# A change to a kernel

A Trainium2 kernel in raw Bass. Each change is traced through the code before it is run; then its result is given, and at the end why.

## The inputs

From the reference program:

~~~python
D_MODEL = 1024
BATCH = 1
SEQ = 256
DEPTH = 1
CHUNK = 64
Q_BLOCK = 2 * CHUNK
HEAD_DIM = 64
CONV_CH = 256
CONV_W = 3
SB_HEADS = 6
FOX_HEADS = 6
SB_DIM = SB_HEADS * HEAD_DIM
FOX_DIM = FOX_HEADS * HEAD_DIM
D_MIX = CONV_CH + SB_DIM + FOX_DIM
D_IN = 3 * CONV_CH + 3 * SB_DIM + 3 * FOX_DIM + FOX_HEADS
N_MOD = 6
N_EXPERTS = 32
TOP_K = 4
D_EXPERT = D_MODEL
SWIGLU_ALPHA = 1.702
SWIGLU_LIMIT = 7.0
EPS = 1e-6
DEPTH_2 = 2
CTX_LEN = 256
GRID_W = 64
NA_HEADS = 6
NA_WIN_ROWS = 8
NA_WIN_COLS = 16
GLA_HEADS = 4
GLA_DK = 32
GLA_DV = 64
GLA_RANK = 16
GLA_GATE_NORM = 16.0
GLA_CHUNK = 64
GQA_Q_HEADS = 6
GQA_KV_HEADS = 2
GQA_REP = GQA_Q_HEADS // GQA_KV_HEADS
Q_BLOCK_2 = 128
ROPE_THETA = 10000.0
ROPE_AXIS_PAIRS = HEAD_DIM // 4
FFN_HIDDEN = ((8 * D_MODEL + 3 * 256 - 1) // (3 * 256)) * 256
NA_W = NA_HEADS * HEAD_DIM
GLA_KW = GLA_HEADS * GLA_DK
GLA_VW = GLA_HEADS * GLA_DV
GQA_QW = GQA_Q_HEADS * HEAD_DIM
GQA_KVW = GQA_KV_HEADS * HEAD_DIM
LN_EPS = 1e-5
def setup_inputs(seed=0):
    out = dict(first_inputs(seed))
    for name, value in second_inputs(seed + 1).items():
        if name != "x":
            out[name + "_2"] = value
    return out
def setup_inputs(seed=0):
    import zlib
    import numpy as np
    out = dict(_drawn_inputs(seed))
    spreads = {}
    factors = {'sb_q_g': 5.863,
     'sb_k_g': 6.691,
     'fox_q_g': 6.221,
     'fox_k_g': 4.97,
     'router_b': 3.468,
     'b_mlp1': 8.0,
     'b_mlp2': 8.0,
     'ctx_2': 4.228,
     'b_ada_2': 5.556,
     'na_rpb_2': 64.0,
     'gla_wa2_2': 6.472,
     'gla_ba_2': 45.082,
     'gla_norm_w_2': 8.0,
     'gqa_qnorm_w_2': 8.0,
     'gqa_knorm_w_2': 8.0}
    for name, (base, spread) in spreads.items():
        noise = np.random.default_rng([zlib.crc32(name.encode()), seed]).standard_normal(out[name].shape)
        drawn = base * np.exp(spread * noise) if base else spread * noise
        out[name] = jnp.asarray(drawn.astype(out[name].dtype))
    for name, factor in factors.items():
        out[name] = (out[name] * factor).astype(out[name].dtype)
    return out
~~~

## The kernel

This version passes the check below. Parts that the changes do not touch are left out, as marked.

~~~python
from contextlib import ExitStack, contextmanager
import numpy as np
import concourse.bass as bass
from concourse import mybir
F32 = mybir.dt.float32
F32R = mybir.dt.float32r
U32 = mybir.dt.uint32
I32 = mybir.dt.int32
ALU = mybir.AluOpType
ACT = mybir.ActivationFunctionType
AX_X = mybir.AxisListType.X
P = 128
D = 1024
KC = D // P
S = 256
HD = 64
HEADS = 6
CONV = 256
EXPERTS = 32
# ... lines 20 to 22 left out
LAYERS = 2
GH, GDK, GDV = 4, 32, 64
# ... lines 25 to 30 stand in the diff
EPS_RMS = 1e-6
EPS_LN = 1e-5
ALPHA = (2.0 * LAYERS) ** 0.25
# ... lines 34 to 39 stand in the diff
CW = 256
MODS = 6 * D // CW
# ... lines 42 to 48 left out
def shape_tables():
    i = np.arange(P)
    f = np.float32
    t = {
# ... lines 53 to 55 left out
        "ones": np.ones((P, 256), f),
        "fold": (i[:, None] % 32 == np.arange(2)[None, :]).astype(f),
        "halves": (i[:, None] // 64 == i[None, :] // 64).astype(f),
# ... lines 59 to 68 stand in the diff
    strict = i[None, :] < i[:, None]
    t["causal"] = np.concatenate([z, np.where(causal, 0, NEG)], 1).astype(f)
    t["strictneg"] = np.concatenate([z, np.where(strict, 0, NEG)], 1).astype(f)
# ... lines 72 to 95 left out
    return np.concatenate(list(t.values()), axis=1)
def pack(parts):
    at, where = 0, {}
# ... lines 99 to 101 left out
    return np.ascontiguousarray(np.concatenate(list(parts.values()), axis=1)), where
# ... lines 103 to 142 left out
        self.sem, self.base, self.count = sem, 0, 0
    def one(self):
        self.count += 1
        return 1
    def at(self, n):
        return self.base + n
class Builder:
    def __init__(self, nc, dram, where):
        self.nc, self.dram, self.where = nc, dram, where
        self.ctx = ExitStack()
        self.counters = []
        self.names = {}
    def sb(self, name, shape, dt=F32, ctx=None):
        self.names[name] = self.names.get(name, 0) + 1
        if self.names[name] > 1:
            name += f"_{self.names[name]}"
        return (ctx or self.ctx).enter_context(self.nc.sbuf_tensor(name, shape, dt))
    def counter(self, name):
        s = Counter(self.ctx.enter_context(self.nc.semaphore(name)))
        self.counters.append(s)
        return s
# ... lines 164 to 170 left out
        at, n = self.where[name]
        return self.vecs[:, at:at + n]
    def tab(self, name):
        at, n = self.twhere[name]
        return self.tables[:, at:at + n]
    def allocate(self):
        nc = self.nc
        self.bank = [self.ctx.enter_context(nc.psum_tensor(f"bank{i}", [P, 512], F32)) for i in range(8)]
        self.ring = self.sb("ring", [P, SLOTS, KC, CW])
        self.landed = [self.ctx.enter_context(nc.semaphore(f"landed{i}")) for i in range(SLOTS)]
# ... lines 181 to 188 left out
        self.pe_ready = self.counter("pe_ready")
        self.dve_ready = self.counter("dve_ready")
# ... lines 191 to 236 left out
        self.n_moe = len(plan)
# ... lines 238 to 257 left out
        self.free_at = []
# ... lines 259 to 261 left out
    def refill(self, sp, chunks):
        end = min(self.next_issue + chunks, self.issue_end)
        for n in range(self.next_issue, end):
            if n >= SLOTS:
                counter, value = self.free_at[n - SLOTS]
# ... lines 267 to 270 left out
    def plan_use(self, groups, whole=()):
        v, split, first = self.sums_ready.count, self.lo_ready.count, self.next_use
# ... lines 273 to 282 left out
    def plan_side(self, sides, bias, nv):
# ... lines 284 to 286 left out
        first = self.next_use
# ... lines 288 to 291 left out
        return dict(first=first, x0=x0, chunks=x1 - x0, bias=bias, nv=nv)
# ... lines 293 to 306 left out
    def side_step(self, pe, side, step):
        x, quarter = step // 4, step % 4
        nv, n = side["nv"], side["first"] + x
        w, landed = self.slot(n)
# ... lines 311 to 321 left out
        pe.wait_ge(self.rows_taken.sem, self.rows_taken.at(side["chunks"]))
        self.side_turn(side, side["chunks"] - 1).then_inc(self.rows_turned.sem, self.rows_turned.one())
# ... lines 324 to 334 left out
    def slot(self, n):
# ... lines 336 to 339 left out
    def split_high(self, act, bufs, first, x):
        depth = bufs[0].shape[1]
        kn, width = self.shape[first + x]
        src, landed = self.slot(first + x)
# ... lines 344 to 348 left out
    def split_low(self, dve, bufs, first, x, nth):
        depth = bufs[0].shape[1]
        kn, width = self.shape[first + x]
        src, _ = self.slot(first + x)
# ... lines 353 to 363 left out
            def _(sp):
                self.load(sp, self.vecs[:, :], self.dram["vecs"])
                self.load(sp, self.tables[:, :], self.dram["tables"])
                self.load(sp, self.res[:, :, 0:S], self.dram["x"])
                self.load(sp, self.res[:, :, S:2 * S], self.dram["ctx"])
                self.refill(sp, SLOTS)
                sp.wait_ge(self.loaded, self.n_loaded)
    def modulation(self, bias, chunks):
        nc = self.nc
        nv, c, pair = 1, self.cond[:, :, 0:1], self.cond_pair[:, :, 0:2]
        src, src_pair = (self.vec(x).rearrange("p (k v) -> p k v", k=KC) for x in ("c", "cc"))
        out = self.bank[7][:, 0:48 * nv].rearrange("p (i v) -> p i v", v=nv)
        n = self.plan_use([1] * chunks, whole=range(chunks))
        with ExitStack() as ctx, self.stage() as block:
            line = self.sb("mod_line", [P, chunks * CW], ctx=ctx)
            @block.gpsimd
            def _(pool):
                nc.gpsimd.memset(self.cond[:, :, :], 0.0).then_inc(self.pool_ready.sem, self.pool_ready.one())
                nc.gpsimd.memset(self.cond_pair[:, :, :], 0.0).then_inc(self.pool_ready.sem, self.pool_ready.one())
            @block.scalar
            def _(act):
                act.wait_ge(self.pool_ready.sem, self.pool_ready.at(2))
                nc.scalar.activation(c, src, ACT.Sigmoid).then_inc(self.act_ready.sem, self.act_ready.one())
                nc.scalar.activation(pair, src_pair, ACT.Sigmoid).then_inc(self.act_ready.sem, self.act_ready.one())
                for i in range(chunks):
                    act.wait_ge(self.sums_ready.sem, self.sums_ready.at(i + 1))
                    nc.scalar.copy(line[:, i * CW:(i + 1) * CW], self.bank[i % 4][:, 0:CW])\
                        .then_inc(self.sums_taken.sem, self.sums_taken.one())
            @block.vector
            def _(dve):
                dve.wait_ge(self.act_ready.sem, self.act_ready.at(1))
                nc.vector.tensor_tensor(c, c, src, ALU.mult).then_inc(self.dve_ready.sem, self.dve_ready.one())
                dve.wait_ge(self.act_ready.sem, self.act_ready.at(2))
                nc.vector.tensor_tensor(pair, pair, src_pair, ALU.mult)
                dve.wait_ge(self.pe_ready.sem, self.pe_ready.at(1))
# ... lines 399 to 402 left out
            def _(pe):
                pe.wait_ge(self.dve_ready.sem, self.dve_ready.at(1))
                for i in range(chunks + 1):
                    if i < chunks:
                        w, landed = self.slot(n + i)
                        pe.wait_ge(self.landed[(n + i) % SLOTS], landed)
# ... lines 409 to 416 left out
                mm.then_inc(self.pe_ready.sem, self.pe_ready.one())
# ... lines 418 to 428 stand in the diff
                    nc.vector.tensor_tensor(self.h[:, k, S:2 * S], self.res[:, k, 0:S],
# ... lines 430 to 434 left out
                dve.wait_ge(self.pe_ready.sem, self.pe_ready.at(1))
# ... lines 436 to 443 left out
            def _(pe):
                for k in range(KC):
                    pe.wait_ge(self.dve_ready.sem, self.dve_ready.at(k + 1))
                    mm = nc.tensor.matmul(total, self.tab("ones")[:, 0:P], self.h[:, k, S:2 * S],
                                          start=(k == 0), stop=(k == KC - 1))
                mm.then_inc(self.pe_ready.sem, self.pe_ready.one())
# ... lines 450 to 472 left out
    def project(self, layout, width, tok, feat):
        nc = self.nc
        tokens = lambda part: part[3] if len(part) > 3 else width
        tiles = lambda part: tokens(part) // P if part[1] == "tok" else 1
        chunks = len(layout)
# ... lines 478 to 489 left out
        with ExitStack() as ctx, self.stage() as block:
# ... lines 491 to 493 left out
            def _(pe):
                at = -1
                for g, (i, (c0, c1), kind, place, t, n_tok) in enumerate(groups()):
                    if i != at:
# ... lines 498 to 501 left out
                        else:
                            w, landed = self.slot(n + i)
# ... lines 504 to 540 left out
            def _(dve):
                for i in nth:
                    self.split_low(dve, bufs, n, i, nth[i])
                    if i == 0:
                        self.input_low(dve, x, width)
            @block.sync
            def _(sp):
                self.refill(sp, chunks)
# ... lines 549 to 558 left out
                        mm = nc.tensor.transpose(self.bank[g % 8][0:rows, P * b:P * b + P], src, self.tab("ident"))
                    mm.then_inc(self.pe_ready.sem, self.pe_ready.one())
            @block.scalar
            def _(act):
                for g in range(0, len(jobs), 2):
                    sources, rows, dst = jobs[g]
                    act.wait_ge(self.pe_ready.sem, self.pe_ready.at(g + 1))
                    nc.scalar.copy(dst, self.bank[g % 8][0:rows, 0:P * len(sources)])\
                        .then_inc(self.act_ready.sem, self.act_ready.one())
            @block.vector
            def _(dve):
                for g in range(1, len(jobs), 2):
                    sources, rows, dst = jobs[g]
                    dve.wait_ge(self.pe_ready.sem, self.pe_ready.at(g + 1))
                    nc.vector.tensor_copy(dst, self.bank[g % 8][0:rows, 0:P * len(sources)])\
                        .then_inc(self.dve_ready.sem, self.dve_ready.one())
    def attention(self, units, name, side=None):
        nc = self.nc
        count = len(units)
        ident = self.tab("ident")
# ... lines 579 to 626 left out
                def _(sp):
                    self.refill(sp, side["chunks"])
# ... lines 629 to 731 left out
            def _(act):
                for i in range(4):
                    self.split_high(act, bufs, n, i)
                    if i == 0:
                        self.input_high(act, x, width)
# ... lines 737 to 755 left out
            def _(sp):
                self.refill(sp, 4)
    def first_block(self):
# ... lines 759 to 761 left out
        with ExitStack() as ctx:
# ... lines 763 to 791 left out
            self.transposes([([ytok[:, t, P * (2 * i + c):P * (2 * i + c) + P] for c in range(2) for t in range(2)], P,
# ... lines 793 to 799 stand in the diff
        sq = self.sb("b1_sq", [P, 768], ctx=ctx)
# ... lines 801 to 804 left out
        side = self.plan_side(SIDES1["conv"], "b_ada", 1)
# ... lines 806 to 809 left out
        with self.stage() as block:
            @block.gpsimd
            def _(pool):
# ... lines 813 to 829 left out
                pool.wait_ge(self.pe_ready.sem, self.pe_ready.at(1))
# ... lines 831 to 834 left out
            def _(sp):
                self.refill(sp, side["chunks"])
# ... lines 837 to 925 left out
    def group_norm(self):
        nc = self.nc
        with ExitStack() as ctx, self.stage() as block:
# ... lines 929 to 947 left out
            def _(pe):
                for c in range(4):
                    pe.wait_ge(self.dve_ready.sem, self.dve_ready.at(c + 1))
                    nc.tensor.matmul(self.bank[c][:, :], self.tab("halves"),
                                                       sq[:, 2 * c:2 * c + 2, :], start=True, stop=True)\
                                                           .then_inc(self.pe_ready.sem, self.pe_ready.one())
# ... lines 954 to 962 left out
    def experts(self):
        with ExitStack() as ctx:
# ... lines 965 to 967 left out
            self.item_place = self.sb("moe_item_place", [P, 2, ITEMW], ctx=ctx)
            self.item_gate = self.sb("moe_item_gate", [P, 2, ITEMW], ctx=ctx)
            self.item_row = self.sb("moe_item_row", [P, ITEMW], ctx=ctx)
# ... lines 971 to 979 stand in the diff
        top = self.sb("rt_top", [P, 2, 8], ctx=ctx)
# ... lines 981 to 986 left out
        chosen = self.sb("rt_chosen", [P, 2, EXPERTS], ctx=ctx)
        chosen_t = self.sb("rt_chosen_t", [EXPERTS, S], ctx=ctx)
        place_t = self.sb("rt_place_t", [EXPERTS, S], ctx=ctx)
# ... lines 990 to 995 stand in the diff
        raw = self.bank[0][:, 0:2 * EXPERTS].rearrange("p (t e) -> p t e", e=EXPERTS)
# ... lines 997 to 1002 stand in the diff
        items = self.tab("iota")[0:EXPERTS, :]
        upto, ones = self.tab("upto"), self.tab("ones")
        pieces = [(t, half) for t in range(2) for half in range(2)]
        side = self.plan_side((0, FRONT2), "b_ada0", 2)
        with self.stage() as block:
            @block.sync
# ... lines 1009 to 1014 stand in the diff
                for t in range(2):
# ... lines 1016 to 1018 left out
                mm.then_inc(self.pe_ready.sem, self.pe_ready.one())
# ... lines 1020 to 1029 left out
                    mm = nc.tensor.transpose(self.bank[1][0:EXPERTS, P * t:P * t + P], comb[:, t, :], self.tab("ident"))
                mm.then_inc(self.pe_ready.sem, self.pe_ready.one())
                pe.wait_ge(self.dve_ready.sem, self.dve_ready.at(3))
                nc.tensor.matmul(among[:, 0:P], chosen[:, 0, :], upto, start=True, stop=True)
# ... lines 1034 to 1047 stand in the diff
                    nc.tensor.matmul(tables[:, 0, t, 0:ITEMW], ones[0:EXPERTS, 0:P], less[:, :], start=False, stop=True)
                    nc.tensor.matmul(tables[:, 1, t, 0:ITEMW], comb_t[:, c], owns[:, :], start=True, stop=True)
                nc.tensor.matmul(ids, self.tab("line")[0:EXPERTS, :], owns[:, :], start=True, stop=True)
                nc.tensor.matmul(used, ones[0:EXPERTS, 0:1], owns[:, :], start=True, stop=True)
                nc.tensor.matmul(first_rows, self.tab("line4")[0:EXPERTS, :], owns[:, :], start=True, stop=True)\
                    .then_inc(self.pe_ready.sem, self.pe_ready.one())
# ... lines 1054 to 1057 left out
            def _(dve):
# ... lines 1059 to 1061 left out
                dve.wait_ge(self.pe_ready.sem, self.pe_ready.at(1))
# ... lines 1063 to 1095 left out
                dve.wait_ge(self.pe_ready.sem, self.pe_ready.at(2))
                nc.vector.tensor_scalar(chosen_t[:, :], self.bank[1][0:EXPERTS, 0:S], 0.0, None, ALU.is_gt)\
# ... lines 1098 to 1125 stand in the diff
                nc.vector.reduce_sum(pairs[:, :], used.rearrange("p (i two) -> p two i", two=2)[:, 0, :], AX_X)\
                    .then_inc(step.sem, step.one())
# ... lines 1128 to 1144 left out
    def mixture(self, comb_t, b2, ctx):
# ... lines 1146 to 1155 stand in the diff
        y = self.sb("moe_y", [PAIR, D], ctx=ctx)
        back = self.sb("moe_back", [PAIR, S], ctx=ctx)
        sel = self.sb("moe_sel", [P, 2, PAIR], ctx=ctx)
# ... lines 1159 to 1165 stand in the diff
        halves_done = self.counter("moe_halves_done")
# ... lines 1167 to 1173 stand in the diff
            @block.tensor
            def _(pe):
# ... lines 1176 to 1183 left out
                def free(i, at):
                    pe.wait_ge(turned_taken.sem, i * products + (4 + at))
                def turn_hidden(i, q, half):
                    pe.wait_ge(hidden.sem, i * 4 + (q + 1))
                    for j in range(2):
# ... lines 1189 to 1195 stand in the diff
                            pe.wait_ge(landed[j % slots], i * 32 + 16 * (j // slots + 1))
# ... lines 1197 to 1212 stand in the diff
                                         skip_group_check=True)
                for d in range(KC):
                    mm = nc.tensor.matmul(acc(d), b2[:, P * d:P * d + P], comb_t[:, :], start=(d % 2 == 0), stop=False,
                                          skip_group_check=True)
                    if d < slots // 2:
                        mm.then_inc(halves_done.sem, 1)
                pe.wait_ge(sel_ready.sem, 1)
                for g in range(4):
# ... lines 1221 to 1235 stand in the diff
                    for g in range(4):
# ... lines 1237 to 1239 left out
                    for t in range(2):
                        mm = nc.tensor.transpose(misc(1)[:, P * t:P * t + P], gated[:, t, :], ident)
# ... lines 1242 to 1253 stand in the diff
                def take(dst, half):
# ... lines 1255 to 1262 left out
                with act.Fori(0, n) as i:
                    sigmoid(i, 0)
                    for q in range(3):
                        sigmoid(i, q + 1)
                        act.wait_ge(turned.sem, i * products + (4 + q + 1))
                        take(hid[:, 2 * q:2 * q + 2, :], q % 2)
                    for g in range(4):
                        act.wait_ge(turned.sem, i * products + (4 + 3 + g + 1))
                        take(x[:, 2 * g:2 * g + 2, :], 1 - g % 2)
                    act.wait_ge(turned.sem, i * products + (4 + 8))
                    take(back[:, :].rearrange("p (k c) -> p k c", k=2), 1)
                    act.wait_ge(turned.sem, i * products + (4 + 9))
                    take(hid[:, 6:8, :], 0)
                    for c in range(2):
                        act.wait_ge(halves_done.sem, i * 12 + (6 + 8 + 2 * c + 2))
                        nc.scalar.copy(y[:, 512 * c:512 * c + 512], out[4 + c][:, :]).then_inc(y_taken.sem, 1)
# ... lines 1279 to 1306 stand in the diff
                        dve.wait_ge(halves_done.sem, i * 12 + (6 + 2 * q + 2))
                        nc.vector.tensor_scalar(g, u[:, 0, :], SWIGLU_LIMIT, None, ALU.min).then_inc(glus.sem, 1)
# ... lines 1309 to 1338 stand in the diff
            def _(dve):
                for d in range(KC):
                    nc.vector.scalar_tensor_tensor(self.res[:, d, 0:S], acc(d), self.mod[:, 5, d, 0:1],
                                                   self.res[:, d, 0:S], ALU.mult, ALU.add)
# ... lines 1343 to 1367 left out
                    mm = nc.tensor.matmul(total, self.tab("ones")[:, 0:P], self.res[:, k, 0:width],
                                          start=(k == 0), stop=(k == KC - 1))
# ... lines 1370 to 1372 left out
                    mm = nc.tensor.matmul(spread, self.tab("ones")[:, 0:P], self.h[:, k, 0:width],
                                          start=(k == 0), stop=(k == KC - 1))
# ... lines 1375 to 1407 left out
    def feed_forward(self, width, vectors):
        nc = self.nc
        fp = FC // PARTS
        with ExitStack() as ctx:
            hid = [self.sb(f"ff_hid_{part}", [P, fp, width], F32R, ctx=ctx) for part in ("hi", "lo")]
# ... lines 1413 to 1473 left out
                    def _(sp):
                        self.refill(sp, fp)
# ... lines 1476 to 1491 left out
                    def _(act):
                        for m in range(at + 1, min(at + outs + 1, total)):
                            self.split_high(act, bufs, n, m)
# ... lines 1495 to 1508 left out
                    def _(sp):
                        self.refill(sp, outs)
# ... lines 1511 to 1514 left out
            def _(sp):
                self.load(sp, bias[:, :, :, :], self.dram["na_bias"][l])
                sp.wait_ge(self.loaded, self.n_loaded)
            @block.vector
            def _(dve):
                dve.wait_ge(self.loaded, self.n_loaded)
                mask = self.tab("colneg").unsqueeze(1).to_broadcast([P, HEADS * 4, 64])
                for t in range(2):
                    v = bias[:, t, :, :].rearrange("p h (r c) -> p (h r) c", c=64)
                    nc.vector.tensor_tensor(v, v, mask, ALU.add)
    def linear_and_norms(self, tok, vz, tiles, asking, l):
        nc = self.nc
        side = self.plan_side(SIDES[l]["norms"], f"b_ada{l}", 2)
# ... lines 1528 to 1543 left out
            def _(pe):
                for step in range(4 * side["chunks"]):
                    self.side_step(pe, side, step)
                self.side_last(pe, side)
            @block.sync
            def _(sp):
                self.refill(sp, side["chunks"])
# ... lines 1551 to 1630 left out
                def _(sp):
                    self.load(sp, levels[:, :, :, :].rearrange("p e m t -> p (e m t)"), self.dram["levels"])
                    sp.wait_ge(self.pool_ready.sem, self.pool_ready.at(1))
                    for e in range(2):
                        self.load(sp, wa[16 * e:16 * e + 16, e, :], self.dram["gla_wa2_2"][l, e])
                    sp.wait_ge(self.loaded, self.n_loaded)
                @block.gpsimd
                def _(pool):
                    nc.gpsimd.memset(wa[:, :, :], 0.0).then_inc(self.pool_ready.sem, self.pool_ready.one())
                    nc.gpsimd.memset(cum[:, :, :, 0:1], 0.0).then_inc(self.pool_ready.sem, self.pool_ready.one())
                    pool.wait_ge(self.pool_ready.sem, self.pool_ready.at(2))
                @block.tensor
                def _(pe):
                    pe.wait_ge(self.loaded, self.n_loaded)
                    for e in range(2):
                        mm = nc.tensor.matmul(self.bank[e][:, :], wa[:, e, :], lr, start=True, stop=True)
                    mm.then_inc(self.pe_ready.sem, self.pe_ready.one())
                @block.scalar
                def _(act):
                    act.wait_ge(self.dve_ready.sem, self.dve_ready.at(1))
                    nc.scalar.activation(tmp[:, :, :], tmp[:, :, :], ACT.Exp, scale=-1.0)\
                        .then_inc(self.act_step.sem, self.act_step.one())
                    act.wait_ge(self.act_step.sem, self.act_step.count)
                    nc.scalar.activation(tmp[:, :, :], tmp[:, :, :], ACT.Ln, bias=1.0)\
                        .then_inc(self.act_ready.sem, self.act_ready.one())
# ... lines 1656 to 1678 left out
                            nc.vector.tensor_tensor_scan(cum[:, e, s, 1:S + 1], self.tab("ones"),
                                                                  gate[:, e, S * s:S * s + S], 0.0, ALU.mult, ALU.add)\
# ... lines 1681 to 1685 left out
                    def _(sp):
                        self.refill(sp, side["chunks"])
# ... lines 1688 to 1710 left out
                def _(act):
                    act.wait_ge(self.dve_ready.sem, self.dve_ready.at(1))
                    nc.scalar.activation(tmp[:, :, 0:S], tmp[:, :, 0:S], ACT.Exp)\
                        .then_inc(self.act_ready.sem, self.act_ready.one())
                    for x in range(side["chunks"] if side else 0):
                        self.side_copy(act, nc.scalar.copy, side, x)
# ... lines 1717 to 1740 left out
        side = self.plan_side(SIDES[l][f"stream{s}"], f"b_ada{l}", 2)
        early = 8
# ... lines 1743 to 1851 left out
                def _(sp):
                    self.refill(sp, side["chunks"])
# ... lines 1854 to 1964 left out
            def _(sp):
                self.load(sp, self.dram["out"], self.res[:, :, 0:S])
                sp.wait_ge(self.loaded, self.n_loaded)
# ... lines 1968 to 1991 left out
    dram = {n: nc.dram_tensor(f"in_{n}", a.shape, mybir.dt.from_np(a.dtype), kind="ExternalInput").ap()
            for n, a in arrays.items()}
# ... lines 1994 to 1998 left out
~~~

## The check

Each version is built for the chip and then run in the instruction-level simulator with its race detector on. The run must end, and the outputs must be finite and agree with the reference within bounds. A version can fail by a data race, a semaphore race, a deadlock, NaN or inf, wrong values, a read of memory that it has not written, or a refusal by the build. The simulator fills memory that was never written with NaN and refuses most reads of bytes that still belong to an earlier tile.

## Change 1, to the kernel above

~~~diff
--- before.py
+++ after.py
@@ -25,6 +25,7 @@
 KV_HEADS = 2
 PLACES = 64
 PAIR = 2 * PLACES
+WIDE, FIXED, UNEVEN = 96, 2, 4
 ITEMS = EXPERTS + TOPK * S // PLACES
 ITEMW = ITEMS + ITEMS % 2 + 2
 LEVELS = (128, 64, 32, 16, 8, 4, 2, 1)
@@ -34,6 +35,8 @@
 NEG = -1e30
 SWIGLU_LIMIT = 7.0
 SWIGLU_ALPHA = 1.702
+MOE_SLOTS, SHARED = 12, 4
+MORE = MOE_SLOTS - 4
 PARTS = 2
 PIECES = ((0, 6), (6, 11))
 SLOTS = 4
@@ -59,10 +62,12 @@
         "headmask": ((i[:, None] // GDK == np.arange(GH)[None, :]) * GDK ** -0.5).astype(f),
         "headdiag": (i[:, None] // GDK == np.arange(GH * GDV)[None, :] // GDV).astype(f),
         "iota": np.tile(np.arange(ITEMW, dtype=f), (P, 1)),
-        "places": np.tile(np.arange(1, PLACES + 1, dtype=f), (P, 1)),
+        "places": np.tile(np.arange(1, WIDE + 1, dtype=f), (P, 1)),
         "line": i.astype(f)[:, None],
         "line4": np.tile(4 * i.astype(f)[:, None], (1, P)),
-        "quarter": np.repeat((i[:, None] - np.arange(4)[None, :]).astype(f), PLACES, axis=1),
+        "quarter": (i[:, None] - np.arange(4)[None, :]).astype(f),
+        "byrank": np.stack([31 - i + 20000 * np.maximum(FIXED - i, 0), -32 * (i < FIXED) + 64, np.select([i == 0, i == 1], [0, -1], -2)],
+                           1).astype(f),
     }
     z = np.zeros((P, P), f)
     causal = i[None, :] <= i[:, None]
@@ -418,11 +423,15 @@
             @block.sync
             def _(sp):
                 self.refill(sp, chunks)
-    def rms_modulate(self, gain, shift, scale):
+    def rms_modulate(self, gain, shift, scale, ahead=None):
         nc = self.nc
         total = self.bank[0][:, 0:S]
         rstd = self.stat[:, 0, 0:S]
         with self.stage() as block:
+            if ahead:
+                @block.sync
+                def _(sp):
+                    ahead(sp)
             @block.vector
             def _(dve):
                 for k in range(KC):
@@ -793,7 +802,6 @@
                               self.h[:, 2 + 2 * i:4 + 2 * i, 0:S]) for i in range(3)])
             self.group_norm()
         self.out_project(S, 1, False)
-        self.rms_modulate("norm2_g", 3, 4)
         self.experts()
     def conv_and_gates(self, tok, conv, vpad, ctx):
         nc = self.nc
@@ -971,9 +979,27 @@
             self.item_expert = self.sb("moe_item_expert", [1, ITEMW], I32, ctx=ctx)
             self.n_pairs = self.sb("moe_n_pairs", [1, 1], I32, ctx=ctx)
             self.turned_h = self.sb("moe_turned_h", [P, 2, D], ctx=ctx)
+            self.moe_more = self.sb("moe_ring", [P, MORE, KC, CW], ctx=ctx)
+            self.moe_landed = [self.counter(f"moe_landed{i}").sem for i in range(MOE_SLOTS)]
+            own = lambda j: SHARED <= j % MOE_SLOTS < SHARED + SLOTS
+            early = [j for j in range(MOE_SLOTS) if not own(j)]
+            self.rms_modulate("norm2_g", 3, 4, lambda sp: [self.moe_load(sp, j, j % 2) for j in early])
             with ExitStack() as inner:
                 self.route(comb, comb_t, b2, inner)
             self.mixture(comb_t, b2, ctx)
+    def moe_piece(self, j):
+        x = j % MOE_SLOTS
+        if SHARED <= x < SHARED + SLOTS:
+            at = self.ring[:, x - SHARED, :, :]
+        else:
+            at = self.moe_more[:, x if x < SHARED else x - SLOTS, :, :]
+        return at.rearrange("p a b -> p (a b)").rearrange("p (k c) -> p k c", k=4)
+    def moe_load(self, sp, j, expert):
+        o, h = j // 4, j // 2 % 2
+        name, c = ("w_mlp1", o) if o < 4 else ("w_mlp2", o - 4)
+        w = self.dram[name][0].rearrange("e (c p) n -> e p c n", p=P)
+        src = w[bass.ds(expert, 1), :, 4 * h:4 * h + 4, 512 * c:512 * c + 512]
+        sp.dma_start(self.moe_piece(j), src.rearrange("e p c n -> (e p) c n")).then_inc(self.moe_landed[j % MOE_SLOTS], 16)
     def route(self, comb, comb_t, b2, ctx):
         nc = self.nc
         lg = self.sb("rt_lg", [P, 2, EXPERTS], ctx=ctx)
@@ -990,6 +1016,12 @@
         n_own = self.sb("rt_n_own", [EXPERTS, 1], ctx=ctx)
         after = self.sb("rt_after", [EXPERTS, 1], ctx=ctx)
         begin = self.sb("rt_begin", [EXPERTS, 1], ctx=ctx)
+        key = self.sb("rt_key", [EXPERTS, 1], ctx=ctx)
+        keys = self.sb("rt_keys", [EXPERTS, EXPERTS], ctx=ctx)
+        above = self.sb("rt_above", [EXPERTS, EXPERTS], ctx=ctx)
+        rank, slot, cap, small, spare = (self.sb(f"rt_{n}", [EXPERTS, 1], ctx=ctx)
+                                         for n in ("rank", "slot", "cap", "small", "spare"))
+        seat = self.sb("rt_seat", [EXPERTS, ITEMW], ctx=ctx)
         owns = self.sb("rt_owns", [EXPERTS, ITEMW], ctx=ctx)
         less = self.sb("rt_less", [EXPERTS, ITEMW], ctx=ctx)
         pairs = self.sb("rt_pairs", [1, 1], ctx=ctx)
@@ -997,6 +1029,8 @@
         rw = self.vec("router_w").rearrange("p (k e) -> p k e", e=EXPERTS)
         among = self.bank[2][0:EXPERTS, 0:S]
         ends = self.bank[2][0:EXPERTS, S:S + 1]
+        key_rows = self.bank[0][0:EXPERTS, 0:EXPERTS]
+        byrank = self.tab("byrank")[0:EXPERTS, :]
         tables = self.bank[3][:, 0:256].rearrange("p (a t i) -> p a t i", a=2, t=2)
         ids, used = self.bank[3][0:1, 256:256 + ITEMW], self.bank[3][0:1, 320:320 + ITEMW]
         first_rows = self.bank[3][:, 384:384 + ITEMW]
@@ -1009,6 +1043,10 @@
             def _(sp):
                 self.load(sp, b2[:, :], self.dram["b_mlp2"][0])
                 self.refill(sp, side["chunks"])
+                for j in range(SHARED, SHARED + SLOTS):
+                    counter, value = self.free_at[self.n_moe - SLOTS + j - SHARED]
+                    sp.wait_ge(counter.sem, value)
+                    self.moe_load(sp, j, j % 2)
                 sp.wait_ge(self.loaded, self.n_loaded)
             @block.tensor
             def _(pe):
@@ -1034,14 +1072,19 @@
                 nc.tensor.matmul(among[:, P:S], chosen[:, 0, :], ones[:, 0:P], start=True, stop=False)
                 nc.tensor.matmul(among[:, P:S], chosen[:, 1, :], upto, start=False, stop=True)\
                     .then_inc(self.pe_ready.sem, self.pe_ready.one())
-                for step in range(12, 15):
+                for step in range(12, 14):
                     self.side_step(pe, side, step)
                 pe.wait_ge(self.dve_ready.sem, self.dve_ready.at(4))
+                nc.tensor.matmul(key_rows, ones[0:EXPERTS, 0:EXPERTS], keys[:, :], start=True, stop=True)\
+                    .then_inc(self.pe_ready.sem, self.pe_ready.one())
+                for step in range(14, 15):
+                    self.side_step(pe, side, step)
+                pe.wait_ge(self.dve_ready.sem, self.dve_ready.at(5))
                 nc.tensor.matmul(ends, upto[0:EXPERTS, 0:EXPERTS], n_own[:, :], start=True, stop=True)\
                     .then_inc(self.pe_ready.sem, self.pe_ready.one())
                 for step in range(15, 18):
                     self.side_step(pe, side, step)
-                pe.wait_ge(self.dve_ready.sem, self.dve_ready.at(5))
+                pe.wait_ge(self.dve_ready.sem, self.dve_ready.at(6))
                 for t in range(2):
                     c = slice(P * t, P * t + P)
                     nc.tensor.matmul(tables[:, 0, t, 0:ITEMW], place_t[:, c], owns[:, :], start=True, stop=False)
@@ -1098,28 +1141,41 @@
                     .then_inc(step.sem, step.one())
                 nc.vector.tensor_copy(comb_t[:, :], self.bank[1][0:EXPERTS, 0:S]).then_inc(step.sem, step.one())
                 dve.wait_ge(self.pe_ready.sem, self.pe_ready.at(3))
-                nc.vector.tensor_scalar(n_own[:, :], among[:, S - 1:S], 0.5, None, ALU.is_gt).then_inc(step.sem, step.one())
-                dve.wait_ge(step.sem, step.count)
+                def then(op):
+                    op.then_inc(step.sem, step.one())
+                    dve.wait_ge(step.sem, step.count)
+                count = among[:, S - 1:S]
+                then(nc.vector.scalar_tensor_tensor(key[:, :], count, 32.0, byrank[:, 0:1], ALU.mult, ALU.add))
+                nc.vector.tensor_scalar(keys[:, :], self.tab("ident")[0:EXPERTS, 0:EXPERTS], key[:, :], None, ALU.mult)\
+                    .then_inc(self.dve_ready.sem, self.dve_ready.one())
+                nc.vector.tensor_tensor(place_t[:, :], among, chosen_t[:, :], ALU.mult)
+                dve.wait_ge(self.pe_ready.sem, self.pe_ready.at(4))
+                then(nc.vector.tensor_scalar(above[:, :], key_rows, key[:, :], None, ALU.is_gt))
+                then(nc.vector.reduce_sum(rank[:, :], above[:, :], AX_X))
+                nc.vector.tensor_scalar(cap[:, :], rank[:, :], FIXED + UNEVEN - 0.5, 32.0, ALU.is_lt, ALU.mult)
+                nc.vector.tensor_scalar(slot[:, :], rank[:, :], -2.0, 2.0 * EXPERTS + 3, ALU.mult, ALU.add)
+                then(nc.vector.tensor_scalar(small[:, :], rank[:, :], EXPERTS - UNEVEN - 0.5, -32.0, ALU.is_gt, ALU.mult))
+                then(nc.vector.scalar_tensor_tensor(cap[:, :], cap[:, :], byrank[:, 1:2], small[:, :], ALU.add, ALU.add))
+                then(nc.vector.tensor_tensor(spare[:, :], count, cap[:, :], ALU.subtract))
+                then(nc.vector.tensor_scalar(n_own[:, :], spare[:, :], 0.5, None, ALU.is_gt))
                 for full in range(PLACES, S, PLACES):
-                    nc.vector.scalar_tensor_tensor(n_own[:, :], among[:, S - 1:S], full + 0.5, n_own[:, :],
-                                                   ALU.is_gt, ALU.add).then_inc(step.sem, step.one())
-                    dve.wait_ge(step.sem, step.count)
-                nc.vector.tensor_tensor(place_t[:, :], among, chosen_t[:, :], ALU.mult)\
+                    op = nc.vector.scalar_tensor_tensor(n_own[:, :], spare[:, :], full + 0.5, n_own[:, :], ALU.is_gt, ALU.add)
+                    if full + PLACES < S:
+                        then(op)
+                op.then_inc(self.dve_ready.sem, self.dve_ready.one())
+                then(nc.vector.scalar_tensor_tensor(slot[:, :], rank[:, :], 2.0, slot[:, :], ALU.mult, ALU.min))
+                then(nc.vector.tensor_tensor(slot[:, :], slot[:, :], byrank[:, 2:3], ALU.add))
+                nc.vector.tensor_scalar(seat[:, :], items, slot[:, :], None, ALU.is_equal)
+                dve.wait_ge(self.pe_ready.sem, self.pe_ready.at(5))
+                nc.vector.tensor_scalar(after[:, :], ends, float(EXPERTS), None, ALU.add)
+                then(nc.vector.scalar_tensor_tensor(begin[:, :], ends, float(EXPERTS), n_own[:, :], ALU.add, ALU.subtract))
+                nc.vector.tensor_scalar(owns[:, :], items, begin[:, :], None, ALU.is_ge)
+                then(nc.vector.tensor_scalar(less[:, :], items, begin[:, :], -float(PLACES), ALU.subtract, ALU.mult))
+                then(nc.vector.scalar_tensor_tensor(owns[:, :], items, after[:, :], owns[:, :], ALU.is_lt, ALU.mult))
+                nc.vector.scalar_tensor_tensor(less[:, :], less[:, :], cap[:, :], owns[:, :], ALU.subtract, ALU.mult)
+                nc.vector.tensor_tensor(owns[:, :], owns[:, :], seat[:, :], ALU.add)\
                     .then_inc(self.dve_ready.sem, self.dve_ready.one())
-                dve.wait_ge(self.pe_ready.sem, self.pe_ready.at(4))
-                nc.vector.tensor_copy(after[:, :], ends).then_inc(step.sem, step.one())
-                nc.vector.tensor_tensor(begin[:, :], ends, n_own[:, :], ALU.subtract).then_inc(step.sem, step.one())
-                dve.wait_ge(step.sem, step.count)
-                nc.vector.tensor_scalar(owns[:, :], items, begin[:, :], None, ALU.is_ge).then_inc(step.sem, step.one())
-                nc.vector.tensor_scalar(less[:, :], items, begin[:, :], -float(PLACES), ALU.subtract, ALU.mult)\
-                    .then_inc(step.sem, step.one())
-                dve.wait_ge(step.sem, step.count)
-                nc.vector.scalar_tensor_tensor(owns[:, :], items, after[:, :], owns[:, :], ALU.is_lt, ALU.mult)\
-                    .then_inc(step.sem, step.one())
-                dve.wait_ge(step.sem, step.count)
-                nc.vector.tensor_tensor(less[:, :], less[:, :], owns[:, :], ALU.mult)\
-                    .then_inc(self.dve_ready.sem, self.dve_ready.one())
-                dve.wait_ge(self.pe_ready.sem, self.pe_ready.at(5))
+                dve.wait_ge(self.pe_ready.sem, self.pe_ready.at(6))
                 nc.vector.tensor_copy(self.item_gate[:, :, :], tables[:, 1, :, 0:ITEMW])
                 nc.vector.tensor_copy(self.item_expert[:, :], ids)
                 nc.vector.tensor_copy(self.item_row[:, :], first_rows)
@@ -1146,10 +1202,10 @@
         nc = self.nc
         assert self.n_moe % SLOTS == 0 and self.n_moe == self.next_use
         self.issue_end = len(self.plan)
-        slots, chunks, products = 12, 24, 9
-        more = self.sb("moe_ring", [P, slots - SLOTS, KC, CW], ctx=ctx)
-        piece = lambda j: (self.ring[:, j % slots, :, :] if j % slots < SLOTS else more[:, j % slots - SLOTS, :, :])\
-            .rearrange("p a b -> p (a b)").rearrange("p (k c) -> p k c", k=4)
+        slots, chunks, products = MOE_SLOTS, 24, 9
+        even, uneven = ((0, 64, 0), (64, 64, 1)), ((0, 32, 0), (32, 32, 0), (64, 32, 0), (96, 32, 1))
+        sides = {even: ((0, PLACES), (PLACES, PLACES)), uneven: ((0, WIDE), (WIDE, PAIR - WIDE))}
+        last_uneven = FIXED // 2 + UNEVEN - 1
         x = self.sb("moe_x", [P, KC, PAIR], ctx=ctx)
         hid = self.sb("moe_hid", [P, KC, PAIR], ctx=ctx)
         glu, lin, sig, act_out = (self.sb(f"moe_{n}", [P, 2, 256], ctx=ctx) for n in ("glu", "lin", "sig", "act"))
@@ -1159,7 +1215,7 @@
         gated = self.sb("moe_gated", [P, 2, PAIR], ctx=ctx)
         row_of = self.sb("moe_row_of", [P, 4, PAIR], ctx=ctx)
         ident, b1 = self.tab("ident"), self.vec("b_mlp1")
-        quarter_of = self.tab("quarter").rearrange("p (q c) -> p q c", q=4)
+        quarter_of = self.tab("quarter").unsqueeze(2)
         acc = lambda d: self.bank[4 + d // 2][:, S * (d % 2):S * (d % 2) + S]
         out = [self.bank[o % 2] for o in range(6)]
         misc = lambda half: self.bank[2 + half][:, 0:S]
@@ -1167,7 +1223,7 @@
         glus, lins, mults, sigs = (self.counter(f"moe_{n}") for n in ("glus", "lins", "mults", "sigs"))
         hidden, turned, turned_taken = (self.counter(f"moe_{n}") for n in ("hidden", "turned_now", "turned_taken"))
         y_taken, sel_ready, rows_ready = (self.counter(f"moe_{n}") for n in ("y_taken", "sel_ready", "rows_ready"))
-        landed = [self.counter(f"moe_landed{i}").sem for i in range(slots)]
+        landed = self.moe_landed
         trips = lambda eng: eng.value_load(self.n_pairs[0:1, 0:1], min_val=1, max_val=ITEMS // 2)
         expert_of = lambda eng, i: eng.value_load(self.item_expert[0:1, bass.ds(i, 1)], min_val=0, max_val=EXPERTS - 1)
         with self.stage() as block:
@@ -1189,7 +1245,7 @@
                         mm = nc.tensor.transpose(misc(half)[:, PAIR * j:PAIR * j + PAIR],
                                                  act_out[:, q % 2, P * j:P * j + P], ident)
                     mm.then_inc(turned.sem, 1)
-                def pieces_of(i, o, lhs):
+                def pieces_of(i, tiles, o, lhs):
                     for h in range(2):
                         for m in range(2):
                             j = 4 * o + 2 * h + m
@@ -1197,16 +1253,15 @@
                         for k in range(4 * h, 4 * h + 4):
                             if o >= 4 and k == 6:
                                 free(i, 9)
-                            for m in range(2):
-                                mm = nc.tensor.matmul(out[o][PLACES * m:PLACES * m + PLACES, :],
-                                                      lhs[:, k, PLACES * m:PLACES * m + PLACES],
-                                                      piece(4 * o + 2 * h + m)[:, k % 4, :],
+                            for c, n_cols, m in tiles:
+                                mm = nc.tensor.matmul(out[o][c:c + n_cols, :], lhs[:, k, c:c + n_cols],
+                                                      self.moe_piece(4 * o + 2 * h + m)[:, k % 4, :],
                                                       start=(o >= 4 and k == 0), stop=(k == KC - 1),
                                                       skip_group_check=True)
                         mm.then_inc(halves_done.sem, 1)
-                def first(i, q):
+                def first(i, tiles, q):
                     nc.tensor.matmul(out[q][:, :], row_of[:, q, :], b1, start=True, stop=False, skip_group_check=True)
-                    pieces_of(i, q, x)
+                    pieces_of(i, tiles, q, x)
                 def put_back(half):
                     for d in range(4 * half, 4 * half + 4):
                         nc.tensor.matmul(acc(d), y[:, P * d:P * d + P], back[:, :], start=False, stop=False,
@@ -1221,15 +1276,15 @@
                     if g >= 2:
                         pe.wait_ge(turned_taken.sem, g - 1)
                     gather(g, 1 - g % 2)
-                with pe.Fori(0, n) as i:
+                def pair(i, tiles):
                     pe.wait_ge(rows_ready.sem, i + 1)
                     free(i, 0)
-                    first(i, 0)
-                    first(i, 1)
+                    first(i, tiles, 0)
+                    first(i, tiles, 1)
                     turn_hidden(i, 0, 0)
-                    first(i, 2)
+                    first(i, tiles, 2)
                     turn_hidden(i, 1, 1)
-                    first(i, 3)
+                    first(i, tiles, 3)
                     free(i, 1)
                     turn_hidden(i, 2, 0)
                     pe.wait_ge(sel_ready.sem, i + 2)
@@ -1242,12 +1297,18 @@
                     mm.then_inc(turned.sem, 1)
                     free(i, 7)
                     turn_hidden(i, 3, 0)
-                    pieces_of(i, 4, hid)
-                    pieces_of(i, 5, hid)
+                    pieces_of(i, tiles, 4, hid)
+                    pieces_of(i, tiles, 5, hid)
                     pe.wait_ge(y_taken.sem, i * 2 + 1)
                     put_back(0)
                     pe.wait_ge(y_taken.sem, i * 2 + 2)
                     put_back(1)
+                for i in range(FIXED // 2):
+                    pair(i, even)
+                with pe.Fori(FIXED // 2, last_uneven + 1) as i:
+                    pair(i, uneven)
+                with pe.Fori(last_uneven + 1, n) as i:
+                    pair(i, even)
             @block.scalar
             def _(act):
                 n = trips(act)
@@ -1279,28 +1340,27 @@
             @block.vector
             def _(dve):
                 n = trips(dve)
-                def select(i):
-                    for m in range(2):
+                def select(i, tiles):
+                    for m, (c, n_places) in enumerate(sides[tiles]):
                         for t in range(2):
-                            mm = nc.vector.tensor_scalar(sel[:, t, PLACES * m:PLACES * m + PLACES], self.tab("places"),
+                            mm = nc.vector.tensor_scalar(sel[:, t, c:c + n_places], self.tab("places")[:, 0:n_places],
                                                          self.item_place[:, t, bass.ds(i * 2 + m, 1)], None,
                                                          ALU.is_equal)
                     mm.then_inc(sel_ready.sem, 1)
-                def select_gated(i):
-                    for m in range(2):
+                def select_gated(i, tiles):
+                    for m, (c, n_places) in enumerate(sides[tiles]):
                         for t in range(2):
-                            nc.vector.tensor_scalar(gated[:, t, PLACES * m:PLACES * m + PLACES], self.tab("places"),
+                            nc.vector.tensor_scalar(gated[:, t, c:c + n_places], self.tab("places")[:, 0:n_places],
                                                     self.item_place[:, t, bass.ds(i * 2 + m, 1)],
                                                     self.item_gate[:, t, bass.ds(i * 2 + m, 1)],
                                                     ALU.is_equal, ALU.mult)
-                def bias_rows(i):
-                    for m in range(2):
-                        mm = nc.vector.tensor_scalar(row_of[:, :, PLACES * m:PLACES * m + PLACES], quarter_of,
+                def bias_rows(i, tiles):
+                    for m, (c, n_places) in enumerate(sides[tiles]):
+                        mm = nc.vector.tensor_scalar(row_of[:, :, c:c + n_places],
+                                                     quarter_of.to_broadcast([P, 4, n_places]),
                                                      self.item_row[:, bass.ds(i * 2 + m, 1)], None, ALU.is_equal)
                     mm.then_inc(rows_ready.sem, 1)
-                select(0)
-                bias_rows(0)
-                with dve.Fori(0, n) as i:
+                def pair(i, tiles, tiles_next):
                     for q in range(4):
                         u = out[q][:, :].rearrange("p (c two) -> p two c", two=2)
                         g, l, s = glu[:, q % 2, :], lin[:, q % 2, :], sig[:, q % 2, :]
@@ -1309,30 +1369,39 @@
                         nc.vector.tensor_scalar(l, u[:, 1, :], SWIGLU_LIMIT + 1, 1 - SWIGLU_LIMIT, ALU.min, ALU.max)\
                             .then_inc(lins.sem, 1)
                         if q == 0:
-                            select_gated(i)
-                            select(i + 1)
+                            select_gated(i, tiles)
+                            select(i + 1, tiles_next)
                         dve.wait_ge(lins.sem, i * 4 + (q + 1))
                         nc.vector.tensor_tensor(l, l, g, ALU.mult).then_inc(mults.sem, 1)
                         if q == 3:
-                            bias_rows(i + 1)
+                            bias_rows(i + 1, tiles_next)
                         dve.wait_ge(mults.sem, i * 4 + (q + 1))
                         dve.wait_ge(sigs.sem, i * 4 + (q + 1))
                         nc.vector.tensor_tensor(act_out[:, q % 2, :], l, s, ALU.mult).then_inc(hidden.sem, 1)
                     dve.wait_ge(hidden.sem, i * 4 + 4)
+                select(0, even)
+                bias_rows(0, even)
+                for i in range(FIXED // 2):
+                    pair(i, even, uneven if i == FIXED // 2 - 1 else even)
+                with dve.Fori(FIXED // 2, last_uneven) as i:
+                    pair(i, uneven, uneven)
+                pair(last_uneven, uneven, even)
+                with dve.Fori(last_uneven + 1, n) as i:
+                    pair(i, even, even)
             @block.sync
             def _(sp):
-                w1 = self.dram["w_mlp1"][0].rearrange("e (c p) n -> e p c n", p=P)
-                w2 = self.dram["w_mlp2"][0].rearrange("e (c p) n -> e p c n", p=P)
                 n = trips(sp)
-                with sp.Fori(0, n) as i:
+                for i in range(FIXED // 2):
+                    for j in range(chunks):
+                        if i > 0 or j >= slots:
+                            sp.wait_ge(halves_done.sem, i * 12 + (j // 2 + 1))
+                            self.moe_load(sp, j, 2 * i + j % 2)
+                with sp.Fori(FIXED // 2, n) as i:
                     e = [expert_of(sp, i * 2 + m) for m in range(2)]
                     for j in range(chunks):
-                        o, h, m = j // 4, j // 2 % 2, j % 2
-                        w, c = (w1, o) if o < 4 else (w2, o - 4)
                         sp.wait_ge(halves_done.sem, i * 12 + (j // 2 + 1))
-                        src = w[bass.ds(e[m], 1), :, 4 * h:4 * h + 4, 512 * c:512 * c + 512]
-                        sp.dma_start(piece(j), src.rearrange("e p c n -> (e p) c n")).then_inc(landed[j % slots], 16)
-                sp.wait_ge(halves_done.sem, n * 12 + 2)
+                        self.moe_load(sp, j, e[j % 2])
+                sp.wait_ge(halves_done.sem, n * 12 + (SHARED + SLOTS) // 2)
                 self.refill(sp, SLOTS)
         with self.stage() as block:
             @block.vector
~~~

### Trace

1. Hunks in order.
- Constants: WIDE=96, FIXED=2, UNEVEN=4, MOE_SLOTS=12, SHARED=4, MORE=8.
- Tables: `places` is 96 wide, `quarter` shrinks to 4 columns, `byrank` is new with 3 columns.
- `rms_modulate` gains a sync block. Its call moves into `experts`, after `moe_ring` and `moe_landed` exist.
- `moe_piece`/`moe_load` are new. The shared ring now serves pieces 4..7 (mod 12).
- `route`: new [32,1], [32,32] and [32,50] tensors, `key_rows` in bank 0, one more `pe_ready` and one more `dve_ready`, loads of pieces 4..7.
- `mixture`: tiles of 64 or 32 columns, pair 0 unrolled, split loops, new refill threshold.

2. Are the early loads safe? `early` is j=0..3 and 8..11. `moe_piece` maps them to moe_more 0..3 and x-SLOTS = 4..7, inside MORE=8. The tensor is allocated before the stage that issues them, and earlier users of those bytes belong to earlier stages. Each early load increments its own semaphore by 16. `moe_landed` counters never call `one()`, so their values stay raw, and PE waits on `i * 32 + 16 * (j // slots + 1)`: 16 for j=0, 32 for j=12. What `stage` does to counters at its end is left out; the use of `base` points to carried values. Their destinations are disjoint from `self.ring`.

3. May pieces 4..7 overwrite ring slots still in use? `moe_load` goes to ring slot j-4, after a wait on `free_at[n_moe - SLOTS + j - SHARED]`. Since n_moe % 4 == 0, entry n_moe-4+k describes slot k. The assert `self.n_moe == self.next_use` places those four as the last planned chunks before the mixture, and `plan_side` runs before the stage. The wait follows `refill(sp, side["chunks"])` on the same queue, so no load that PE needs sits behind it. No cycle shows.

4. Routing handshakes. PE now waits dve_ready 4, 5, 6 and posts pe_ready 4 (key_rows), 5 (ends), 6 (tables). DVE posts 4 with `keys`, waits pe_ready 4, posts 5 with the last `n_own` op, waits pe_ready 5, posts 6 with `owns`, waits pe_ready 6. In the loop, full=64 and 128 go through `then`; at 192, 192+64<256 is false, so `op` carries the dve_ready increment. Counts agree. Another waiter in the omitted lines cannot be seen.

5. Could DVE read its own results stale? The Trainium skill's VectorE page warns that a same-engine read after write needs a semaphore. `key` is under `then` before `keys`. `above`, `rank` are under `then`. `cap` and `slot` carry no increment, but the following `small` is under `then`; VectorE is FIFO, so they precede it. `cap`, `spare`, `n_own` are each waited. `slot` is updated twice, each waited, before `seat`. `after` precedes the waited `begin`; the first `owns` precedes the waited `less`; the second `owns` is waited. The final `less` reads that old `owns`, and the next op adds `seat` into it: write after read, with no wait between. `chosen_t` for `place_t` is covered by the wait after `key`. `n_own` for `begin` is ordered through PE.

6. PSUM. `key_rows` is bank 0, [0:32, 0:32], over old logits; PE waits dve_ready 4, later than the softmax work that consumed them. DVE reads it only after pe_ready 4. Bank 2: `among` is read by `place_t` and by `count` in `spare`, all before dve_ready 5, and `ends` is written into bank 2 only after 5. Neither pair collides. Banks of the side steps are partly left out.

7. Ranking by hand. Key is 32·count + 31 - i, plus 40000 for expert 0 and 20000 for expert 1. Others reach at most 8192+29; expert 1 is at least 20030 and at most 28222; expert 0 at least 40031. So ranks 0 and 1 are fixed, and the 31-i term breaks ties. The matmul with ones puts key n into every row. Slots: rank 0 → 0; rank 1 → min(2,65)-1 = 1; rank 2 → 2; rank 31 → min(62,5)-2 = 3; rank 5 → 8; rank 28 → 9; rank 6 → 10; rank 27 → 11; rank 16 → 30; rank 17 → 31. All 32 are distinct.

8. Caps: experts 0 and 1 get 32+32 = 64; ranks 2..5 get 32+64 = 96; middle ranks 64; ranks 28..31 get 32. Slots 2..9 are pairs 1..4, wide on the even side. `last_uneven` = 1+4-1 = 4. This agrees.

9. Overflow: n_own is ceil(spare/64), up to four. `begin` and `after` add 32. `less` becomes -64(item-begin) - cap on overflow columns only, so place runs 1..64 there; seat columns have less=0 and place 1..cap. ITEMW is 50, and the furthest read `select(i + 1)` at n=24 touches 49. Unowned items give place 0, matching nothing.

10. Mixture loops. PE: pair 0 even, Fori 1..4 uneven, Fori 5..n-1 even. DVE: pair 0 (next uneven), Fori 1..3, pair 4 (next even), Fori 5..n-1. `select(0, even)` starts. The tile for each pair's `sel`, `gated` and `row_of` equals PE's. Items 0..31 are always seated, so n ≥ 16 and no loop runs backwards.

11. Is an output at partition 96 with 32 columns legal? The TensorE page allows starts 0/32/64/96 and column tiles into one bank on disjoint partitions. Each start at o≥4 clears only its own quadrant, so `start` per tile does not erase a neighbour; o<4 tiles accumulate onto the full-width bias matmul. The four tiles share the row tile, so the PSUM page's warning about different row tiles does not apply.

12. Weight recycling. halves_done begins with six from `acc`. j=12 waits 7, meaning pieces 0 and 1 of pair 0 are consumed. Pair 1, j=0 waits 13 = 6+7, pieces 12 and 13. Pair 0 skips j<12, preloaded from experts j%2, matching items 0 and 1. At the end the ring holds j=16..19; their last half gives 6+12(n-1)+10 = 12n+4, and the code waits n*12+(4+4)//2. Exact.

13. Operands: `quarter_of.to_broadcast([P, 4, n_places])` fits row_of[:, :, c:c+n]; `places` sliced to 96 stays within the table. The 64 KiB ring now coexists with route's small tensors instead of only with the mixture's roughly 25 KiB; that set looks smaller, and the total cannot be formed.

14. Weighing: nothing found fails. The riskiest new access is the write of pieces 4..7 into `self.ring` during routing, closed by `sp.wait_ge(counter.sem, value)` with the matching slot index. Remaining doubt lies in omitted stage and side code and in whether another waiter uses the renumbered counters. The forecast is a pass.

Verdict before the run: it passes the check (chance of passing: 81 in 100).

### Result

The version passed the check. It also gave the right result on a Trainium2 chip.

## Why change 1 passed

A near version failed with a data race:

~~~text
PsumBankConflict: PSUM bank conflict (core 0): PE WRITE(bank2) and the earlier DVE READ(bank2) both use PSUM bank 2, partitions 0-31, and nothing orders them: the earlier instruction is DVE instruction #260 and engine PE is only synchronized with DVE instructions through #259.
Prior Instruction I-3038 : DVE TensorTensor out=[dt.float32@rt_place_t_set:[[256, 32], [1, 256]]] in=[dt.float32@bank2_set:[[512, 32], [1, 256]], dt.float32@rt_chosen_t_set:[[256, 32], [1, 256]]] op=AluOpType.mult 
[cut]
~~~

From that version to this one:

~~~diff
--- before.py
+++ after.py
@@ -1030,5 +1030,5 @@
         among = self.bank[2][0:EXPERTS, 0:S]
         ends = self.bank[2][0:EXPERTS, S:S + 1]
-        key_rows = self.bank[2][0:EXPERTS, S + 32:S + 32 + EXPERTS]
+        key_rows = self.bank[0][0:EXPERTS, 0:EXPERTS]
         byrank = self.tab("byrank")[0:EXPERTS, :]
         tables = self.bank[3][:, 0:256].rearrange("p (a t i) -> p a t i", a=2, t=2)
~~~

The riskiest moment comes just after DVE posts its fourth `dve_ready`. That increment sits on the `keys` instruction. The next DVE instruction, `nc.vector.tensor_tensor(place_t[:, :], among, chosen_t[:, :], ALU.mult)`, reads `among` in bank 2 and carries no increment. PE waits only for `self.dve_ready.at(4)` before its `key_rows` matmul, so that matmul and the `place_t` read are unordered.

What keeps this right is `key_rows = self.bank[0][0:EXPERTS, 0:EXPERTS]`: the unordered write goes to another bank. The near version put `key_rows` in bank 2. Its message names PE WRITE(bank2) against DVE instruction #260, which is the `rt_place_t` multiply, with PE "only synchronized with DVE instructions through #259". Disjoint columns did not help, since the PSUM page says two engines on one bank and quadrant collide whatever the address.

PE's next printed write to bank 2, `ends`, waits for `self.dve_ready.at(5)`. That increment is on the last `n_own` instruction, after the `place_t` and `spare` reads, so it is ordered.

The trace in hindsight. The forecast was right. Step 6 decided it, but only in part: it put `key_rows` in bank 0 and ordered `ends` after the fifth `dve_ready`. It did not say that the `place_t` read overlaps the `key_rows` matmul, so that the choice of bank alone separates them.

Step 9 is false in "up to four". The smallest cap a heavily loaded expert can have is 64, so spare is at most 256-64 = 192; it passes 0.5, 64.5 and 128.5 but not 192.5, giving three. The 32 caps go to ranks 28 to 31, whose counts are too small to exceed one.

Step 6 on the old logits and the last step's doubt about other counter waiters rested on left-out lines; the pass settles both for the checker.

To carry over. When a new matmul is released by an increment that sits before a later read on another engine, list the PSUM banks read after that increment and before that engine waits for the matmul; keep the matmul's output in another bank (or quadrant), or order the matmul behind those reads, as `ends` is, since disjoint columns are not enough.
